# A change to a kernel

A Trainium2 kernel in raw Bass. Each change is traced through the code before it is run; then its result is given, and at the end why.

## The inputs

From the reference program:

~~~python
D_MODEL = 2048
BATCH = 1
SEQ = 256
DEPTH = 1
DEC_BATCH = 8
DEC_SEQ = 8
PAST_LEN = 2048
PAGE_SIZE = 128
NORM_EPS = 1e-6
RWKV_HEAD_DIM = 64
RWKV_WIDTH = D_MODEL // 2
RWKV_HEADS = RWKV_WIDTH // RWKV_HEAD_DIM
W_LORA = 96
A_LORA = 96
G_LORA = 256
RWKV_PROJ = 3 * RWKV_WIDTH + W_LORA + A_LORA + G_LORA
RWKV_GN_EPS = 64e-5
V_DIM = 128
MLA_WIDTH = D_MODEL - RWKV_WIDTH
MLA_HEADS = MLA_WIDTH // V_DIM
Q_LORA = 512
KV_LORA = 256
NOPE_DIM = 128
ROPE_DIM = 64
ROPE_THETA = 10000.0
MLA_SCALE = (NOPE_DIM + ROPE_DIM) ** -0.5
Q_BLOCK = 128
IN_PROJ = RWKV_PROJ + Q_LORA + KV_LORA + ROPE_DIM
MIX_WIDTH = RWKV_WIDTH + MLA_WIDTH
MEM_TOKENS = 256
MEM_HEADS = 4
MEM_HEAD_DIM = 128
MEM_WIDTH = MEM_HEADS * MEM_HEAD_DIM
MEM_SCALE = MEM_HEAD_DIM ** -0.5
N_GROUPS = 4
EXPERTS_PER_GROUP = 8
N_EXPERTS = N_GROUPS * EXPERTS_PER_GROUP
TOP_K = 2
EXPERT_FF = 512
MOE_BLOCK = 128
kernel_name = "hymba_rwkv7_mla_hmoe_step"
F32 = jnp.float32
~~~

The reference program's inputs, by name, type and shape:

~~~text
x_prompt: float32 [1, 256, 2048]
x_sample: float32 [8, 8, 2048]
mem_prompt: float32 [1, 256, 2048]
cache_kv_latent: float32 [1, 160, 128, 256]
cache_k_rope: float32 [1, 160, 128, 64]
cache_mem_k: float32 [1, 8, 256, 4, 128]
cache_mem_v: float32 [1, 8, 256, 4, 128]
state_rwkv: float32 [1, 8, 16, 64, 64]
state_rwkv_shift: float32 [1, 8, 3520]
page_table: int32 [8, 16]
ln_mix_g: float32 [1, 2048]
w_in: float32 [1, 2048, 4352]
rwkv_mu: float32 [1, 3520]
rwkv_w0: float32 [1, 1024]
rwkv_w_w2: float32 [1, 96, 1024]
rwkv_a0: float32 [1, 1024]
rwkv_w_a2: float32 [1, 96, 1024]
rwkv_w_g2: float32 [1, 256, 1024]
rwkv_k_k: float32 [1, 1024]
rwkv_k_a: float32 [1, 1024]
rwkv_r_k: float32 [1, 16, 64]
rwkv_gn_g: float32 [1, 1024]
rwkv_gn_b: float32 [1, 1024]
mla_q_norm_g: float32 [1, 512]
mla_w_qb: float32 [1, 512, 1536]
mla_kv_norm_g: float32 [1, 256]
mla_w_kvb: float32 [1, 256, 2048]
w_out: float32 [1, 2048, 2048]
ln_mem_g: float32 [1, 2048]
mem_norm_g: float32 [1, 2048]
w_mq: float32 [1, 2048, 512]
w_mk: float32 [1, 2048, 512]
w_mv: float32 [1, 2048, 512]
w_mo: float32 [1, 512, 2048]
ln_moe_g: float32 [1, 2048]
w_router_c: float32 [1, 2048, 4]
b_router_c: float32 [1, 4]
w_router_f: float32 [1, 2048, 32]
b_router_f: float32 [1, 32]
w_gate: float32 [1, 32, 2048, 512]
w_up: float32 [1, 32, 2048, 512]
w_down: float32 [1, 32, 512, 2048]
final_norm_g: float32 [2048]
~~~

## The kernel

This version passes the check below. Parts that the changes do not touch are left out, as marked.

~~~python
import math
from contextlib import ExitStack
import concourse.bass as bass
import numpy as np
from concourse import mybir
F32 = mybir.dt.float32
I32 = mybir.dt.int32
ALU = mybir.AluOpType
ACT = mybir.ActivationFunctionType
AX = mybir.AxisListType
D = 2048
DT = D // 128
SEQ, NB, ND = 256, 8, 8
TILE = (128, 128, NB * ND)
T = sum(TILE)
# ... lines 16 to 27 left out
NE = NG * EG
FF = 512
SL = 64
# ... lines 31 to 56 left out
        at, n = TABLE_AT[name]
# ... lines 58 to 94 left out
class Shared:
    def __init__(self):
        self.finished = []
    def semaphore(self, nc, name):
        self.finished.append(nc.alloc_semaphore(name))
        return self.finished[-1]
# ... lines 101 to 108 left out
        at, n = VECTOR_AT[name]
        return self.vectors[:, at:at + n]
    def table(self, name):
        at, n = TABLE_AT[name]
# ... lines 113 to 122 left out
def front_and_project(nc, d, S, outs):
    total = len(IN_TILES)
    MIXED = [s for s, (t, _, _) in enumerate(IN_TILES) if t < 28]
    with ExitStack() as ctx:
        sem = lambda n: S.semaphore(nc, "in_" + n)
        sb = lambda n, s, t=F32: ctx.enter_context(nc.sbuf_tensor(n, s, t))
        ps = lambda n: ctx.enter_context(nc.psum_tensor(n, [128, 512], F32))
        wh0 = sb("w_in_high0", [128, DT, 128], FR); x_ss = sb("x_ss", [128, 3]); x_root = sb("x_root", [128, 3]); x_inv = sb("x_inv", [128, 3])
        one_mu = sb("one_mu", [128, 28]); ends = sb("mix_ends", [128, 2, 9, 14]); one_ka = sb("one_ka", [128, HP]); neg_kk = sb("neg_kk", [128, HP])
        with nc.sbuf_tensor("x_tokens", [128, 3, D], F32) as x, nc.sbuf_tensor("vector_rows", [128, 2, 128], F32) as rows, nc.sbuf_tensor("prev_rows", [8, RPROJ], F32) as prev_rows:
# ... lines 133 to 137 left out
        last = S.st_out[0:126, 0:256]
# ... lines 139 to 144 left out
        sq, nrm, root = part(0, T), part(1, T), part(2, T)
# ... lines 146 to 160 left out
        squares = [S.xh[:, :, :].rearrange("p t n -> p (t n)")[:, D * e:D * e + D] for e in (0, 1, 0)]
# ... lines 162 to 526 left out
CHAIN = [(1, 0), (2, 3), (4, 5), (6, 7)] + [(0, 0)] * 5
# ... lines 528 to 532 left out
    both = lambda m, q, e: [((m, q, h), e) for h in range(2)]
# ... lines 534 to 544 left out
        first, second = CHAIN[c]
# ... lines 546 to 569 left out
def rwkv_heads(nc, d, S, outs, sb):
    with ExitStack() as ctx:
        sem = lambda n: S.semaphore(nc, n)
        ident = S.ident
        X_W, SOLVE_W, TMP_W = 5120, HP * 576, 3840
        names = [("cum", FULL), ("epos", HP * 336), ("bb", FULL), ("tmp", TMP_W), ("einv", FULL), ("X", X_W), ("solve", SOLVE_W), ("st_in", 2048), ("extra", 512)]
        at = {n: sum(w for _, w in names[:i]) for i, (n, _) in enumerate(names)}
        S.arena = sb("rw_arena", [128, sum(w for _, w in names)])
        S.at_X, S.at_solve = at["X"], at["solve"]
# ... lines 579 to 595 left out
        rows = {n: x[:, 0:2048].rearrange("p (m n) -> p m n", n=128) for n, x in tok.items()}
# ... lines 597 to 605 left out
        S.nn = flat("X", 0, 4096).rearrange("p (c j n) -> p c j n", c=NCH, j=HP)
        assert at["epos"] == at["cum"] + FULL and HP * 336 >= 2560 and at["tmp"] == at["bb"] + FULL and FULL + 1536 == 4096
        S.y = y = S.al
# ... lines 609 to 614 left out
        bank = [ctx.enter_context(nc.psum_tensor(f"hb{i}", [128, 512], F32)) for i in range(8)]
# ... lines 616 to 618 left out
        B = lambda n: bank[AT[n] % 8]
# ... lines 620 to 641 left out
        with nc.Block() as block:
# ... lines 643 to 708 left out
            def _(pe):
# ... lines 710 to 953 left out
                for c in range(HP + 1):
                    first, second = CHAIN[c]
# ... lines 956 to 982 left out
            def _(act):
# ... lines 984 to 1048 left out
                def squares(p):
# ... lines 1050 to 1079 left out
            def _(dve):
# ... lines 1081 to 1093 left out
                def evict(n):
# ... lines 1095 to 1100 left out
                    src, halves = B(n)[:, :], lambda x: S.table(x).rearrange("p (z t) -> p z t", z=2).unsqueeze(1).to_broadcast([128, 8, 2, CH])
# ... lines 1102 to 1188 left out
                def invert(p):
                    empty_of(dve, "A", ("gs", p))
                    dve.reciprocal(inv_g[p], inv_g[p]).then_inc(g_inverted, 1)
# ... lines 1192 to 1207 left out
                for c in range(HP + 1):
                    first, second = CHAIN[c]
# ... lines 1210 to 1232 left out
def mla_project(nc, d, S, outs):
    with ExitStack() as ctx:
        sb = lambda n, s, t=F32: ctx.enter_context(nc.sbuf_tensor(n, s, t))
        ps = lambda n, s=(128, 512): ctx.enter_context(nc.psum_tensor(n, list(s), F32))
        sem = lambda n: S.semaphore(nc, n)
# ... lines 1238 to 1242 left out
        squares = S.q_lat[:, 0, 0:6, :]
        bank = [ps(f"p_proj{i}") for i in range(4)]; p_rot = [ps("p_rot0"), ps("p_rot1")]; p_tok = [ps("p_tok0"), ps("p_tok1")]
        qb_in = [sem("qb_in_first"), sem("qb_in_rest")]; kvb_in = sem("kvb_in")
        produced = sem("q_produced"); copied = [sem("q_copied_v"), sem("q_copied_a")]; gained = sem("q_gained"); squared = sem("feature_squared"); sums_made = sem("feature_sums_made"); summed = sem("feature_summed"); rooted = sem("feature_rooted")
        inverted = sem("feature_inverted"); turned_by = sem("rope_scaled"); key_steps = sem("key_steps"); latents = sem("latents_made")
# ... lines 1248 to 1258 left out
        at = {output: k for k, output in enumerate(outputs)}
# ... lines 1260 to 1441 left out
def mla_prompt(nc, d, S):
    with ExitStack() as ctx:
        sb = lambda n, s, t=F32: ctx.enter_context(nc.sbuf_tensor(n, s, t))
        ps = lambda n, s=(128, 1024): ctx.enter_context(nc.psum_tensor(n, list(s), F32))
        sem = lambda n: S.semaphore(nc, n)
# ... lines 1447 to 1453 left out
        with nc.Block() as block:
            @block.sync
            def _(sp):
                sp.wait_ge(q_apart, 2)
                for a in range(4):
                    rows = slice(32 * a, 32 * a + 32)
# ... lines 1460 to 1462 left out
                for a in range(4):
                    rows = slice(32 * a, 32 * a + 32)
# ... lines 1465 to 1468 left out
            def _(pool):
# ... lines 1470 to 1472 left out
                last_row = pool.to_reg(NPHYS * 8 - 1)
# ... lines 1474 to 1554 left out
            def _(act):
                def exponentials(g):
# ... lines 1557 to 1560 left out
                    for x in range(4):
                        act.activation(prob[:, g % 2, x, 0:w], score[:, g % 2, x, 0:w], ACT.Exp, bias=stat[:, 1, g, x:x + 1], scale=MLA_SCALE,
                                       accum_out=stat[:, 2, g, x:x + 1]).then_inc(exped, 1)
# ... lines 1564 to 1572 left out
NBUF = 3
NCB = (KVL + ROPE) // 32
def page_buffers(nc, S, sb):
    S.lat = [sb(f"lat{i}", [128, NPG, KVL]) for i in range(NBUF)]; S.rope = [sb(f"rope{i}", [128, NPG, ROPE]) for i in range(NBUF)]
    S.key_turned = S.semaphore(nc, "k_turned")
    S.lat_in = [S.semaphore(nc, f"lat_in{i}") for i in range(NBUF)]; S.rope_in = [S.semaphore(nc, f"rope_in{i}") for i in range(NBUF)]
def first_keys(S, c):
    home, at = (S.lat[NBUF - 1], 512 * c) if c < 8 else (S.rope[NBUF - 1], 512 * (c - 8))
# ... lines 1581 to 1584 left out
def gather_pages(pool, d, S, b, last_row):
    for cache, dst, signal in ((d['cache_kv_latent'][0], S.lat, S.lat_in), (d['cache_k_rope'][0], S.rope, S.rope_in)):
        pool.indirect_dma_start(out=dst[b % NBUF][:, :, :].rearrange("p k n -> p (k n)"), out_offset=None, in_=cache.rearrange("i (r k) n -> (i r) (k n)", r=8),
                                in_offset=bass.IndirectOffsetOnAxis(ap=S.page_rows[:, b:b + 1], axis=0), bounds_check=last_row, oob_is_err=False).then_inc(signal[b % NBUF], 16)
def mla_sample(nc, d, S):
    with ExitStack() as ctx:
        sb = lambda n, s, t=F32: ctx.enter_context(nc.sbuf_tensor(n, s, t))
        ps = lambda n, s=(128, 512): ctx.enter_context(nc.psum_tensor(n, list(s), F32))
        sem = lambda n: S.semaphore(nc, n)
# ... lines 1594 to 1603 left out
        with nc.Block() as block:
# ... lines 1605 to 1609 left out
            def _(pool):
                last_row = pool.to_reg(NPHYS * 8 - 1)
# ... lines 1612 to 1766 left out
def heads_out(nc, d, S):
    w = d['w_out'][0].rearrange("(t p) n -> p t n", p=128)
    with ExitStack() as ctx:
        sem = lambda n: S.semaphore(nc, "ho_" + n)
        sb = lambda n, s, t=F32: ctx.enter_context(nc.sbuf_tensor("ho_" + n, s, t))
        ps = lambda n: ctx.enter_context(nc.psum_tensor("ho_" + n, [128, 512], F32))
# ... lines 1773 to 1856 left out
def memory_in(nc, d, S, outs):
# ... lines 1858 to 1860 left out
    with ExitStack() as ctx:
        sb = lambda n, s, t=F32: ctx.enter_context(nc.sbuf_tensor(n, s, t))
        sem = lambda n: S.semaphore(nc, "mi_" + n)
# ... lines 1864 to 1868 left out
        squares = spare[:, D:D + 4 * T]; total, part = squares[:, 0:2 * T], squares[:, 2 * T:4 * T]
        mem_k = spare[:, D + 4 * T:D + 4 * T + 1024].rearrange("p (i n) -> p i n", i=2); x_root, x_inv = (spare[:, D + 4 * T + 1024 + T * i:D + 4 * T + 1024 + T * i + T] for i in range(2))
        mem_ss = sb("mem_ss", [128, 2, 2]); mem_sum = sb("mem_sum", [128, 2]); mem_root = sb("mem_root", [128, 2]); mem_inv = sb("mem_inv", [128, 2])
        bank = [ctx.enter_context(nc.psum_tensor(f"mi_bank{i}", [128, 512], F32)) for i in range(8)]
# ... lines 1873 to 2069 left out
def memory_attend(nc, d, S):
    with ExitStack() as ctx:
        sb = lambda n, s, t=F32: ctx.enter_context(nc.sbuf_tensor(n, s, t))
        ps = lambda n, s=(128, 1024): ctx.enter_context(nc.psum_tensor(n, list(s), F32))
        sem = lambda n: S.semaphore(nc, n)
# ... lines 2075 to 2081 left out
        S.wmo_in = [sem(f"wmo_in{i}") for i in range(4)]
# ... lines 2083 to 2235 left out
STILLS = (10, 21)
RING = NE - len(STILLS)
HALF = NE // 2
def load_still(sp, d, S, g, k):
    before = sum(n for _, _, n in S.still_parts[g][:k])
    at, first, n = S.still_parts[g][k]
    sp.dma_start(at[:, FF * first:FF * first + FF * n], w_granule(d, 4 + g % 2, STILLS[g // 2])[:, FF * before:FF * before + FF * n]).then_inc(S.still_in[g], 16)
def still_tile(S, g, t):
    for at, first, n in S.still_parts[g]:
# ... lines 2245 to 2247 left out
def memory_out_and_route(nc, d, S):
    T = S.T
    with ExitStack() as ctx:
        sb = lambda n, s, t=F32: ctx.enter_context(nc.sbuf_tensor(n, s, t))
        ps = lambda n, s=(128, 512): ctx.enter_context(nc.psum_tensor(n, list(s), F32))
        sem = lambda n: S.semaphore(nc, n)
        w_out = [out_weights(S), sb("w_mo", [128, MEMH, D // 2])]
        w_router, bias, xT, ident = S.w_router, S.router_bias, S.xT, S.ident
        x2 = [S.w[4][:, 0:D], S.w[4][:, D:2 * D], S.w[5][:, 0:D]]; gains = S.w[5][:, D:2 * D]
        w_gained = sb("w_router_gained", [128, DT, NG + NE]); logitsT = sb("logits_T", [NG + NE, T])
        squares = S.tables_sb[:, TABLE_AT["centre"][0] + MEMH * T:TABLE_AT["centre"][0] + MEMH * T + 3 * 512].rearrange("p (i n) -> p i n", i=3); ss = sb("x2_ss", [128, 3, 4]); ssum = sb("x2_ssum", [128, 3]); root = sb("x2_root", [128, 3]); inv = sb("x2_inv", [128, 3]); early_root = sb("early_root", [128, 1])
# ... lines 2259 to 2267 left out
        sel = sb("sel", [128, 3, NE])
        valid = sb("valid", [128, 3])
        before = S.tables_sb[:, TABLE_W - 128:TABLE_W]
# ... lines 2271 to 2286 left out
        with nc.Block() as block:
# ... lines 2288 to 2314 left out
            def _(pool):
# ... lines 2316 to 2349 left out
                for i in range(3):
                    pool.tensor_scalar(S.row_of[:, i, :, 0], sel[:, i, :], 0.0, token[:, i:i + 1], ALU.mult, ALU.add).then_inc(rows_made, 1)
            @block.tensor
            def _(pe):
# ... lines 2354 to 2389 left out
                for i, n in enumerate(TILE):
                    for ii in range(i):
                        pe.matmul(p_pos[:, 32 * i:32 * i + 32], ones, sel[:, ii, :], start=(ii == 0), stop=False)
                    mm = pe.matmul(p_pos[:, 32 * i:32 * i + 32], before[:, :], sel[:, i, :], start=(i == 0), stop=True)
                mm.then_inc(positions, 1)
                for i in range(3):
                    mm = pe.matmul(p_count[:, 0:NE], ones, sel[:, i, :], start=(i == 0), stop=(i == 2))
                mm.then_inc(counted, 1)
                unread(p_turn[4], 1)
            @block.scalar
            def _(act):
# ... lines 2401 to 2407 left out
                def square_rows(use):
# ... lines 2409 to 2413 left out
                    act.activation(squares[0:n, i, :], p_turn[use % 5][0:n, :], ACT.Square, accum_out=ss[0:n, i, q:q + 1]).then_inc(turn_squared, 1)
# ... lines 2415 to 2422 left out
                act.activation(root[:, :], ssum[:, :], ACT.Sqrt, bias=S.eps[:, :], scale=1.0 / D).then_inc(rooted, 1)
# ... lines 2424 to 2426 left out
                act.wait_ge(inverted, 1)
                for i, n in enumerate(TILE):
# ... lines 2429 to 2432 left out
                    act.activation(S.h3[0:n, i, :, :], S.h3[0:n, i, :, :], ACT.Copy, scale=inv[0:n, i:i + 1]).then_inc(h3_scaled, 1)
            @block.vector
            def _(dve):
# ... lines 2436 to 2443 left out
                dve.tensor_tensor(w_gained[:, :, :], w_router[:, :, :], S.vec("ln_moe").unsqueeze(2).to_broadcast([128, DT, NG + NE]), ALU.mult).then_inc(gained, 1)
# ... lines 2445 to 2457 left out
                dve.tensor_reduce(ssum[:, :], ss[:, :, :], AX.X, ALU.add).then_inc(summed, 1)
                dve.wait_ge(rooted, 1)
                dve.reciprocal(inv[:, :], root[:, :]).then_inc(inverted, 1)
                dve.wait_ge(inverted, 1)
# ... lines 2462 to 2488 left out
                dve.tensor_tensor(sel[:, :, :].rearrange("p a (g e) -> p a g e", g=NG), hot4, spread(hot), ALU.mult).then_inc(sel_ready, 1)
# ... lines 2490 to 2505 left out
                step(dve.scalar_tensor_tensor(S.pos_of[:, :, 0:NE], p_pos[:, 0:96].rearrange("p (a e) -> p a e", a=3), 1.0, sel[:, :, :], ALU.add, ALU.mult))
# ... lines 2507 to 2509 left out
def experts(nc, d, S, outs, ident):
    with ExitStack() as ctx:
        sb = lambda n, s, t=F32: ctx.enter_context(nc.sbuf_tensor(n, s, t))
        ps = lambda n, s=(128, 512): ctx.enter_context(nc.psum_tensor(n, list(s), F32))
        sem = lambda n: S.semaphore(nc, n)
        sel = sb("slot_sel", [128, 3, 2 * SL]); rowf = sb("rowf", [128, 1]); weight = sb("slot_weight", [128, 1]); row = sb("row", [128, 1], I32)
        xg = sb("xg", [128, 8, 128])
        xgT = sb("xgT", [128, 8, 2, SL])
        act_g = sb("act_g", [128, FF // 2]); hid = sb("hid", [128, FF // 2])
        hidT = sb("hidT", [128, 2, 2, SL])
        y = sb("y_slots", [128, D // 2])
        w_still = sb("w_still", [128, 5 * FF])
        p_xg = ps("p_xg", (128, 1024)); p_xgT = ps("p_xgT", (128, 1024)); p_g = ps("p_g"); p_u = ps("p_u"); p_y = ps("p_y", (128, 1024))
        w = S.w
        w_free = [sem(f"w_free{g}") for g in range(6)]
        w_in = S.w_in
        sel_made = sem("sel_made"); gathered = [sem("gathered_first"), sem("gathered_last")]; rows_found = sem("rows_found")
        xg_v = sem("xg_v"); xg_a = sem("xg_a"); xgT_done = sem("xgT_done"); xgT_v = sem("xgT_v"); xgT_a = sem("xgT_a")
# ... lines 2528 to 2538 stand in the diff
            with eng.If(most < SL + 1):
                end(0)
            with eng.Else():
                with eng.Fori(1, SLOTS_MAX // SL) as r:
                    body(r)
                end(SLOTS_MAX // SL - 1)
            eng.nop()
        with nc.Block() as block:
            @block.sync
            def _(sp):
                def load(g, e, r, unused=0):
                    sp.wait_ge(w_free[g], NE * r + e - unused)
                    sp.dma_start(w[g][:, :], w_granule(d, g, e)).then_inc(w_in[g], 16)
                def body(r):
                    if not isinstance(r, int):
                        for g in range(6):
                            load(g, 0, r)
                    first = 1
                    for still in STILLS:
                        with sp.Fori(first, still) as e:
# ... lines 2559 to 2563 left out
                            load(g, still + 1, r, 1)
                        for g in range(4):
                            load(g, still + 1, r)
                        if isinstance(r, int) and first == 1:
                            most = largest(sp)
                        first = still + 2
# ... lines 2570 to 2577 stand in the diff
                S.still_parts[3].append((w_still, 0, 5))
                load_still(sp, d, S, 2, 2)
                load_still(sp, d, S, 3, 0)
                load_still(sp, d, S, 3, 1)
                def end(last):
# ... lines 2583 to 2600 stand in the diff
                def gather(b):
                    for i in range(3):
                        for h in range(2):
                            mm = pe.matmul(p_xg[SL * h:SL * h + SL, 512 * b:512 * b + 512], sel[:, i, SL * h:SL * h + SL],
                                           S.h3[:, i, 8 * h + 4 * b:8 * h + 4 * b + 4, :].rearrange("k t p -> k (t p)"),
                                           start=(i == 0), stop=(i == 2))
                    mm.then_inc(gathered[b], 1)
                def find_rows(k):
                    for i in range(3):
                        mm = pe.matmul(p_g[:, 256:260], sel[:, i, :], S.row_of[:, i, bass.ds(k, 1), :].rearrange("k e c -> k (e c)"),
                                       start=(i == 0), stop=(i == 2))
                    mm.then_inc(rows_found, 1)
                def turn_tokens(n):
                    pe.wait_ge(xg_v, n)
                    pe.wait_ge(xg_a, n)
                    for t in range(8):
                        mm = pe.transpose(p_xgT[:, 128 * t:128 * t + 128], xg[:, t, :], ident[:, :])
                    mm.then_inc(xgT_done, 1)
                def turn_hidden(n):
                    pe.wait_ge(hid_done, n)
# ... lines 2621 to 2630 stand in the diff
                            for h in range(2):
                                mm = pe.matmul(acc[SL * h:SL * h + SL, 0:FF // 2], xgT[:, t, g // 2, :], w[g][:, FF * t + FF // 2 * h:FF * t + FF // 2 * h + FF // 2],
                                               start=(g < 2 and t == 0), stop=(g >= 2 and t == 7))
                        mm.then_inc(w_free[g], 1)
                def down(g, r, e, skipped):
                    still = isinstance(e, int) and e in STILLS
                    kept = 2 * STILLS.index(e) + g if still else 0
# ... lines 2638 to 2641 left out
                    for j in range(2):
                        for b in range(2):
                            for h in range(2):
                                t = 4 * j + 2 * h + b
                                tile = still_tile(S, kept, t) if still else w[4 + g][:, 512 * t:512 * t + 512]
                                mm = pe.matmul(p_y[SL * h:SL * h + SL, 512 * b:512 * b + 512], hidT[:, j, g, :], tile,
                                               start=(g == 0 and j == 0), stop=(g == 1 and j == 1))
                    mm.then_inc(w_free[4 + g], 1)
                def body(r):
                    if isinstance(r, int):
                        pe.wait_ge(w_in[0], 16)
                        pe.matmul(p_y[:, 0:512], ident[:, :], w[0][:, 0:512], start=True, stop=True)
# ... lines 2654 to 2658 left out
                    def expert(e, skipped=0):
                        n = NE * r + e + 1
                        up(n)
# ... lines 2662 to 2671 left out
                    first = 0
                    for skipped, still in enumerate(STILLS):
                        with pe.Fori(first, still) as e:
                            expert(e, skipped)
                        expert(still)
                        if isinstance(r, int) and first == 0:
                            most = largest(pe)
                        first = still + 1
# ... lines 2680 to 2715 stand in the diff
                slot_shift = S.shift[:, 0:1]
                def select(k):
                    slots = S.slot_of[:, :].rearrange("p (q s) -> p q s", s=2)[:, bass.ds(k, SL), :].rearrange("p q s -> p (q s)")
                    for i in range(3):
                        ins = dve.tensor_scalar(sel[:, i, :], slots, slot_shift, S.pos_of[:, i, bass.ds(k, 1)], ALU.add, ALU.is_equal)
                    ins.then_inc(sel_made, 1)
                def copy_xg(n):
                    dve.wait_ge(gathered[0], n)
                    dve.tensor_copy(xg[:, 0:4, :].rearrange("p t q -> p (t q)"), p_xg[:, 0:512]).then_inc(xg_v, 1)
                def copy_rows(n):
                    dve.wait_ge(rows_found, n)
                    dve.tensor_scalar(rowf[:, :], p_g[:, 257:258], S.no_row[:, :], None, ALU.mult).then_inc(row_sum, 1)
                    dve.wait_ge(row_sum, 3 * n - 2)
                    dve.scalar_tensor_tensor(rowf[:, :], p_g[:, 256:257], S.row_base[:, :], rowf[:, :], ALU.add, ALU.subtract).then_inc(row_sum, 1)
                    dve.tensor_copy(weight[:, :], p_g[:, 258:259]).then_inc(row_sum, 1)
                def copy_xgT(n):
                    dve.wait_ge(xgT_done, n)
                    dve.tensor_copy(xgT[:, 0:4, :, :].rearrange("p t h s -> p (t h s)"), p_xgT[:, 0:512]).then_inc(xgT_v, 1)
                def hidden(n):
                    dve.wait_ge(y_free, n)
                    dve.wait_ge(row_sum, 3 * n)
                    dve.tensor_copy(row[:, :], rowf[:, :]).then_inc(row_made, 1)
                    dve.wait_ge(silu_done, n)
                    dve.scalar_tensor_tensor(hid[:, :].rearrange("s (k p) -> s p k", k=2), p_u[:, 0:FF // 2].rearrange("s (p k) -> s p k", k=2), weight[:, :],
                                             act_g[:, :].rearrange("s (p k) -> s p k", k=2), ALU.mult, ALU.mult).then_inc(hid_done, 1)
                def copy_hidT(n):
                    dve.wait_ge(hid_turned, n)
                    dve.tensor_copy(hidT[:, :, :, :].rearrange("p j h s -> p (j h s)"), p_xgT[:, 0:256]).then_inc(hidT_done, 1)
                def copy_y(n):
                    dve.wait_ge(w_free[5], n)
                    dve.tensor_copy(y[:, 0:512], p_y[:, 0:512]).then_inc(y_v, 1)
                def body(r):
                    if isinstance(r, int):
# ... lines 2749 to 2754 stand in the diff
                    copy_xg(NE * r + 1)
                    copy_rows(NE * r + 1)
                    copy_xgT(NE * r + 1)
                    def expert(e):
                        n = NE * r + e + 1
# ... lines 2760 to 2764 left out
                        copy_xgT(n + 1)
                        copy_y(n)
                    with dve.Fori(0, HALF) as e:
                        expert(e)
                    most = largest(dve) if isinstance(r, int) else None
# ... lines 2770 to 2807 stand in the diff
                def copy_xg(n):
                    act.wait_ge(gathered[1], n)
                    act.copy(xg[:, 4:8, :].rearrange("p t q -> p (t q)"), p_xg[:, 512:1024]).then_inc(xg_a, 1)
                def copy_xgT(n):
                    act.wait_ge(xgT_done, n)
                    act.copy(xgT[:, 4:8, :, :].rearrange("p t h s -> p (t h s)"), p_xgT[:, 512:1024]).then_inc(xgT_a, 1)
                def silu(n):
                    act.activation(act_g[:, :], p_g[:, 0:FF // 2], ACT.Silu).then_inc(silu_done, 1)
                def copy_y(n):
# ... lines 2817 to 2822 stand in the diff
                        silu(n)
                        copy_xg(n + 1)
                        copy_xgT(n + 1)
                        copy_y(n)
                    with act.Fori(0, HALF) as e:
                        act.wait_ge(w_free[3], NE * r + e + 1)
                        rest(NE * r + e + 1)
                    most = largest(act) if isinstance(r, int) else None
                    with act.Fori(HALF, NE - 1) as e:
# ... lines 2832 to 2855 stand in the diff
                last_row = pool.to_reg(2 * T - 1)
                pool.nop().then_inc(y_free, 1)
                def scatter(n):
                    pool.wait_ge(row_made, n)
                    pool.wait_ge(y_v, n)
                    pool.wait_ge(y_a, n)
                    pool.nop(nofuse=True)
                    pool.indirect_dma_start(out=halves, out_offset=bass.IndirectOffsetOnAxis(ap=row[:, 0:1], axis=0),
                                            in_=y[:, :], in_offset=None, bounds_check=last_row, oob_is_err=False, compute_op=ALU.add).then_inc(y_out, 16)
                    pool.wait_ge(y_out, 16 * n)
                    pool.nop().then_inc(y_free, 1)
                def body(r):
                    if not isinstance(r, int):
                        scatter(NE * r)
                    with pool.Fori(0, HALF) as e:
                        scatter(NE * r + e + 1)
                    most = largest(pool) if isinstance(r, int) else None
                    with pool.Fori(HALF, NE - 1) as e:
                        scatter(NE * r + e + 1)
# ... lines 2875 to 2880 stand in the diff
        sb = lambda n, s, t=F32: ctx.enter_context(nc.sbuf_tensor(n, s, t))
        sem = lambda n: ctx.enter_context(nc.semaphore(n))
        S = Shared()
        S.T = T
        S.x2_dram = nc.dram_tensor("x2_dram", [T, D], F32).ap()
        S.last_dram = nc.dram_tensor("last_dram", [126, 256], F32).ap()
        S.xT_dram = nc.dram_tensor("xT_dram", [128, DT * T], F32).ap()
        S.tables_sb = sb("tables_sb", [128, TABLE_W]); S.vectors = sb("vectors", [128, 256]); S.eps = sb("eps", [128, 1])
        S.ident = S.table("ident")
        S.slot_of = sb("slot_of", [128, 3 * SL]); S.no_row = sb("no_row", [128, 1]); S.row_base = sb("row_base", [128, 1]); S.row_of = sb("row_of", [128, 3, NE, 4])
        S.pos_of = sb("pos_of", [128, 3, NE + 1]); S.most = sb("most", [128, 1], I32); S.shift = sb("shift", [128, 1])
        S.shifted = sem("shifted"); S.w_in = [sem(f"w_in_e{g}") for g in range(6)]
        low = sb("low", [128, 3 * D]); S.low_row = low
        at = [0]
        def part(n, *shape):
            size = math.prod(shape)
            out = low[0:n, at[0]:at[0] + size]
            at[0] += size
            assert at[0] <= 3 * D
            return out.rearrange("p (a b) -> p a b", a=shape[0]) if len(shape) == 2 else out
        S.qa, S.kv, S.kr, S.k, S.sg, S.st_out = part(128, 4, T), part(128, 2, T), part(64, T), part(128, 8, T), part(128, 2, T), part(128, 512)
        at[0] = 0
        S.mem_kT, S.mem_v, S.mem_q = part(128, MEMH, MEM), part(128, 2, 512), part(128, MEMH, T)
        S.mem_o = S.tables_sb[:, TABLE_AT["centre"][0]:TABLE_AT["centre"][0] + MEMH * T].rearrange("p (h n) -> p h n", h=MEMH)
        S.o_lat = low[:, 0:2 * MH * T].rearrange("p (c h n) -> p c h n", c=2, h=MH)
        S.probT_s = low[:, 2 * MH * T:2 * MH * T + 1024].rearrange("p (j n) -> p j n", j=8)
        S.h3 = low[:, :].rearrange("p (i t q) -> p i t q", i=3, t=DT)
        with ExitStack() as c1:
# ... lines 2909 to 2911 left out
            with ExitStack() as c2:
# ... lines 2913 to 2915 left out
                with ExitStack() as c3:
                    sb3 = lambda n, s, t=F32: c3.enter_context(nc.sbuf_tensor(n, s, t))
                    S.xh, S.xl = sb3("x_high", [128, DT, T], FR), sb3("x_low", [128, DT, T], FR); S.raw = [sb3(f"w_in_raw{i}", [128, DT, 128]) for i in range(RAWS)]
                    S.prev = sb3("mix_prev", [128, 28, NB]); S.raw_in = [S.semaphore(nc, f"raw_in{i}") for i in range(RAWS)]
# ... lines 2920 to 2929 left out
            S.q_lat = cq.enter_context(nc.sbuf_tensor("q_lat", [128, 2, MH, T], F32))
            with ExitStack() as c2:
# ... lines 2932 to 2935 left out
                with ExitStack() as c3:
                    S.qn = c3.enter_context(nc.sbuf_tensor("qn", [128, 4, T], F32)); S.w_qb = c3.enter_context(nc.sbuf_tensor("w_qb", [128, 4, MH * (NOPE + ROPE)], F32))
                    mla_project(nc, d, S, outs)
                at = TABLE_AT["centre"][0]
                assert at + D <= TABLE_AT["cos"][0] and at + 3 * NB * 64 <= TABLE_AT["after64"][0]
                late_table = S.tables_sb[:, at:at + D]
# ... lines 2942 to 2955 left out
            memory_in(nc, d, S, outs)
            with ExitStack() as c2:
                S.mem_k_s = c2.enter_context(nc.sbuf_tensor("mem_k_s", [128, NB, 2, 512], F32))
                memory_attend(nc, d, S)
            S.w = [sb1(f"w_expert{g}", [128, 4096]) for g in range(6)]
            mix_row, x_row = S.mix[:, :, :].rearrange("p t n -> p (t n)"), S.xT[:, :, :].rearrange("p t n -> p (t n)")
            table_row = S.tables_sb[:, TABLE_AT["headsum"][0]:TABLE_W]
            S.still_parts = [[(mix_row, 0, 8)], [(x_row, 0, 5), (x_row, 5, 2), (x_row, 7, 1)], [(mix_row, 8, 2), (x_row, 8, 2), (table_row, 0, 4)], [(table_row, 4, 3)]]
# ... lines 2964 to 2971 stand in the diff
def kernel(**inputs):
    import concourse.bacc as _bacc
    from concourse.bass_utils import run_bass_kernel_spmd as _run
    nc = _bacc.Bacc("TRN2", target_bir_lowering=False, num_devices=1)
    arrays, d = {}, {}
    for name, value in list(inputs.items()) + [("tables", tables())]:
        a = np.ascontiguousarray(value)
        arrays[f"in_{name}_dram"] = a
        d[name] = nc.dram_tensor(f"in_{name}_dram", a.shape, mybir.dt.from_np(a.dtype), kind="ExternalInput").ap()
    outs = [nc.dram_tensor(f"out_{i}_dram", shape, F32, kind="ExternalOutput").ap() for i, shape in enumerate(OUTPUTS)]
    build(nc, d, outs)
    results = _run(nc, [arrays], core_ids=[0]).results[0]
    return tuple(results[f"out_{i}_dram"] for i in range(len(OUTPUTS)))
~~~

## The check

Each version is built for the chip and then run in the instruction-level simulator with its race detector on. The run must end, and the outputs must be finite and agree with the reference within bounds. A version can fail by a data race, a semaphore race, a deadlock, NaN or inf, wrong values, a read of memory that it has not written, or a refusal by the build. The simulator fills memory that was never written with NaN and refuses most reads of bytes that still belong to an earlier tile.

## Change 1, to the kernel above

~~~diff
--- before.py
+++ after.py
@@ -2528,11 +2528,14 @@
         gate_up = sem("gate_up"); silu_done = sem("silu_done"); hid_done = sem("hid_done"); hid_turned = sem("hid_turned")
         hidT_done = sem("hidT_done"); y_done = sem("y_done"); y_v = sem("y_v"); y_a = sem("y_a"); y_out = sem("y_out"); y_free = sem("y_free")
         halves = S.x2_dram.rearrange("t (h n) -> (t h) n", h=2)
-        row_sum = sem("row_sum"); row_made = sem("row_made"); sel_turned = sem("sel_turned"); scattered = sem("scattered"); last_added = sem("last_added"); y_kept = sem("y_kept")
-        selT = xg[:, 0:3, :]; into = [(p_xgT[:, 0:512], p_xgT[:, 512:1024], p_xg[:, 0:512], p_xg[:, 512:1024]), (p_g, p_u, p_y[:, 0:512], p_y[:, 512:1024])]
-        into.append((p_xgT[:, 0:512], p_xgT[:, 512:1024])); pair_sum = p_xg[:, 0:1]; pairs_summed = sem("final_pairs_summed")
-        ss = sb("final_ss", [128, 3, 4]); x = S.final_x; squares = S.w[1][:, 0:D]; out = [S.w[3][:, 0:D], S.w[4][:, 0:D], S.w[5][:, 0:D // 2]]
-        squared = sem("final_squared"); root = sem("final_root"); inverted = sem("final_inverted"); ready = sem("out_ready"); stored = sem("stored")
+        row_sum = sem("row_sum"); row_made = sem("row_made"); y_kept = sem("y_kept")
+        g_rows = xg[:, :, :].rearrange("p t q -> p (t q)"); g_in = sem("final_g_in"); ones_set = sem("final_ones"); g_spread = sem("final_g_spread"); g_kept = sem("final_g_kept"); g_folded = sem("final_g_folded"); g_times = sem("final_g_times")
+        g_parts = [(0, 0, 512, p_xg[:, 0:512]), (0, 512, 512, p_xg[:, 512:1024]), (64, 0, 512, p_xgT[:, 512:1024]), (64, 512, 256, p_xgT[:, 256:512]), (64, 768, 256, p_g[:, 256:512])]
+        ss = sb("final_ss", [128, 4, 4]); x = S.final_x; g_full, g_fold, slot_x = S.final_g; xs_in = sem("final_slots_in"); slot_added = sem("final_slot_added"); index = sb("final_index", [128, 1], I32); indexed = sem("final_indexed")
+        squares = [S.w[1][:, 0:D], S.w[1][:, 0:D], S.w[1][:, 0:D // 2], S.w[1][:, D:D + D // 2]]; out = [S.w[3][:, 0:D], S.w[0][:, 0:D], S.w[2][:, 0:D // 2], S.w[2][:, D // 2:D]]
+        pair_sum = [None, None, p_u[:, 0:1], p_u[:, 1:2]]; pairs_summed = sem("final_pairs_summed")
+        squared = sem("final_squared"); root = sem("final_root"); inverted = sem("final_inverted"); ready = sem("out_ready"); second_ready = sem("out_second_ready")
+        stored = [sem("prompt_stored"), sem("samples_stored")]; slots_stored = sem("slots_stored")
         largest = lambda eng: eng.value_load(S.most[0:1, 0:1], min_val=1, max_val=SLOTS_MAX)
         def rounds(eng, body, end):
             most = body(0)
@@ -2570,8 +2573,6 @@
                     with sp.Fori(first, NE) as e:
                         for g in range(6):
                             load(g, e, r)
-                    for g in range(4):
-                        sp.wait_ge(w_free[g], NE * r + NE)
                     sp.nop(nofuse=True)
                     if isinstance(r, int):
                         return most
@@ -2583,18 +2584,19 @@
                     sp.wait_ge(w_free[5], NE * last + STILLS[-1] + 1)
                     sp.wait_ge(y_kept, 1)
                     for i in range(2):
-                        sp.dma_start(S.final_x[i], S.x2_dram[128 * i:128 * i + 128, :]).then_inc(S.final_in[i], 16)
+                        sp.dma_start(x[i], S.x2_dram[128 * i:128 * i + 128, :]).then_inc(S.final_in[i], 16)
                     for h in range(2):
-                        sp.dma_start(S.final_x[2][64 * h:64 * h + 64, :], S.x2_dram[SEQ:T, D // 2 * h:D // 2 * h + D // 2]).then_inc(S.final_in[2], 16)
-                    sp.dma_start(S.final_g, d['final_norm_g'].unsqueeze(0).to_broadcast([128, D])).then_inc(S.final_g_in, 16)
+                        sp.dma_start(x[2][64 * h:64 * h + 64, :], S.x2_dram[SEQ:T, D // 2 * h:D // 2 * h + D // 2]).then_inc(S.final_in[2], 16)
+                    sp.wait_ge(ready, 1)
+                    sp.dma_start(outs[0][0, 0:128, :], out[0]).then_inc(stored[0], 16)
+                    sp.wait_ge(ready, 2)
                     for h in range(2):
-                        sp.dma_start(S.final_g_halves[64 * h:64 * h + 64, :], d['final_norm_g'][D // 2 * h:D // 2 * h + D // 2].unsqueeze(0).to_broadcast([64, D // 2])).then_inc(S.final_g_in, 16)
-                    for i in range(2):
-                        sp.wait_ge(ready, i + 1)
-                        sp.dma_start(outs[0][0, 128 * i:128 * i + 128, :], out[i]).then_inc(stored, 16)
-                    sp.wait_ge(ready, 3)
-                    sp.dma_start(outs[1].rearrange("b t n -> (b t) n")[:, 0:D // 2], out[2][0:64, :]).then_inc(stored, 16)
-                    sp.wait_ge(stored, 64)
+                        sp.dma_start(outs[1].rearrange("b t n -> (b t) n")[:, D // 2 * h:D // 2 * h + D // 2], out[2][64 * h:64 * h + 64, :]).then_inc(stored[1], 16)
+                    sp.wait_ge(second_ready, 1)
+                    sp.dma_start(outs[0][0, 128:256, :], out[1]).then_inc(stored[0], 16)
+                    for kind in range(2):
+                        sp.wait_ge(stored[kind], 32)
+                    sp.wait_ge(slots_stored, 32)
                 rounds(sp, body, end)
             @block.tensor
             def _(pe):
@@ -2621,10 +2623,18 @@
                     for j in range(2):
                         mm = pe.transpose(p_xgT[:, 128 * j:128 * j + 128], hid[:, 128 * j:128 * j + 128], ident[:, :])
                     mm.then_inc(hid_turned, 1)
-                def up(n):
+                def spread_gain(n):
+                    pe.wait_ge(g_in, 32 * n)
+                    pe.wait_ge(ones_set, n)
+                    for at, first, width, bank in g_parts:
+                        mm = pe.matmul(bank, sel[at:at + 1, 0, :], g_rows[at:at + 1, first:first + width], start=True, stop=True)
+                    mm.then_inc(g_spread, 1)
+                def up(n, last=None):
                     pe.wait_ge(xgT_v, n)
                     pe.wait_ge(xgT_a, n)
                     for g in range(4):
+                        if g == 3 and last is not None:
+                            spread_gain(last)
                         pe.wait_ge(w_in[g], 16 * n)
                         acc = (p_g, p_u)[g % 2]
                         for t in range(8):
@@ -2680,36 +2690,23 @@
                     with pe.Fori(first, NE - 1) as e:
                         expert(e, len(STILLS))
                     n = NE * r + NE
-                    for i in range(3):
-                        mm = pe.transpose(p_xg[:, 128 * i:128 * i + 128], sel[:, i, :], ident[:, :])
-                    mm.then_inc(sel_turned, 1)
-                    up(n)
+                    up(n, r + 1)
                     turn_hidden(n)
                     pe.wait_ge(hidT_done, n)
                     pe.wait_ge(y_free, n)
                     down(0, r, NE - 1, len(STILLS))
                     down(1, r, NE - 1, len(STILLS))
-                    pe.wait_ge(y_v, n)
-                    pe.wait_ge(y_a, n)
                     pe.nop(nofuse=True)
                     if isinstance(r, int):
                         return most
                 def end(last):
-                    for i in range(2):
-                        for b in range(2):
-                            for h in range(2):
-                                hh = slice(SL * h, SL * h + SL)
-                                pe.matmul(into[i][2 * b + h][:, :], selT[hh, i, :], y[hh, 512 * b:512 * b + 512], start=True, stop=True).then_inc(scattered, 1)
-                    for b in range(2):
-                        pe.wait_ge(last_added, 1 + b)
+                    pe.wait_ge(hid_done, NE * (last + 1))
+                    for i in (2, 3):
+                        pe.wait_ge(squared, i + 1)
                         for h in range(2):
-                            hh = slice(SL * h, SL * h + SL)
-                            pe.matmul(into[2][b][hh, :], selT[hh, 2, 0:64], y[hh, 512 * b:512 * b + 512], start=True, stop=True).then_inc(scattered, 1)
-                    pe.wait_ge(squared, 3)
-                    for h in range(2):
-                        for k in range(2):
-                            ins = pe.matmul(pair_sum[64 * h:64 * h + 64, :], ident[:, 64 * k:64 * k + 64], ss[:, 2, 0:1], start=(k == 0), stop=(k == 1))
-                    ins.then_inc(pairs_summed, 1)
+                            for k in range(2):
+                                ins = pe.matmul(pair_sum[i][64 * h:64 * h + 64, :], ident[:, 64 * k:64 * k + 64], ss[:, i, 0:1], start=(k == 0), stop=(k == 1))
+                        ins.then_inc(pairs_summed, 1)
                 rounds(pe, body, end)
             @block.vector
             def _(dve):
@@ -2749,6 +2746,7 @@
                         dve.memset(S.shift[:, :], 0.0).then_inc(S.shifted, 1)
                         dve.wait_ge(S.shifted, 1)
                     else:
+                        copy_y(NE * r)
                         dve.tensor_scalar(S.shift[:, :], S.shift[:, :], float(SL), None, ALU.add).then_inc(S.shifted, 1)
                         dve.wait_ge(S.shifted, r + 1)
                     select(0)
@@ -2770,38 +2768,46 @@
                     with dve.Fori(HALF, NE - 1) as e:
                         expert(e)
                     n = NE * r + NE
-                    dve.wait_ge(sel_turned, r + 1)
-                    dve.tensor_copy(selT.rearrange("p i q -> p (i q)"), p_xg[:, 0:384])
+                    dve.memset(sel[:, 0, :], 1.0).then_inc(ones_set, 1)
                     hidden(n)
                     copy_hidT(n)
-                    copy_y(n)
                     return most
-                def add_last(i):
-                    dve.wait_ge(S.final_in[i], 16)
+                def keep_gain(last):
+                    dve.wait_ge(w_free[5], NE * last + STILLS[-1] + 1)
+                    dve.wait_ge(g_spread, last + 1)
+                    dve.tensor_copy(g_full[:, 0:1024], p_xg[:, :]).then_inc(g_kept, 1)
+                def index_samples():
+                    dve.tensor_scalar(rowf[:, :], rowf[:, :], float(2 * SEQ), float(4 * T), ALU.is_lt, ALU.mult).then_inc(indexed, 1)
+                    dve.wait_ge(indexed, 1)
+                    dve.tensor_copy(index[:, :], rowf[:, :]).then_inc(indexed, 1)
+                    dve.wait_ge(indexed, 2)
+                    dve.tensor_tensor(index[:, :], index[:, :], row[:, :], ALU.add).then_inc(indexed, 1)
+                    dve.wait_ge(indexed, 3)
+                    dve.tensor_scalar(index[:, :], index[:, :], -2 * SEQ, None, ALU.add).then_inc(indexed, 1)
+                def add_slots(last):
+                    dve.wait_ge(xs_in, 16)
+                    dve.wait_ge(w_free[5], NE * (last + 1))
                     for b in range(2):
-                        for h in range(2):
-                            dve.wait_ge(scattered, 4 * i + 2 * b + h + 1)
-                            o = x[i][:, 1024 * h + 512 * b:1024 * h + 512 * b + 512]
-                            dve.tensor_tensor(o, o, into[i][2 * b + h][:, :], ALU.add).then_inc(last_added, 1)
-                def add_halves():
-                    dve.wait_ge(S.final_in[2], 32)
-                    for b in range(2):
-                        dve.wait_ge(scattered, 8 + 2 * b + 2)
-                        o = x[2][:, 512 * b:512 * b + 512]
-                        dve.tensor_tensor(o, o, into[2][b], ALU.add).then_inc(last_added, 1)
-                def scale(i):
+                        o = slot_x[:, 512 * b:512 * b + 512]
+                        dve.tensor_tensor(o, o, p_y[:, 512 * b:512 * b + 512], ALU.add).then_inc(slot_added, 1)
+                def invert(i):
                     dve.wait_ge(root, i + 1)
                     dve.reciprocal(ss[:, i, 2:3], ss[:, i, 1:2]).then_inc(inverted, 1)
+                def scale(i, rows, gain):
+                    invert(i)
                     dve.wait_ge(inverted, i + 1)
-                    dve.wait_ge(S.final_g_in, 48)
-                    dve.scalar_tensor_tensor(out[i], x[i], ss[:, i, 2:3], S.final_g if i < 2 else S.final_g_halves, ALU.mult, ALU.mult).then_inc(ready, 1)
+                    dve.scalar_tensor_tensor(out[i], rows, ss[:, i, 2:3], gain, ALU.mult, ALU.mult).then_inc(ready, 1)
                 def end(last):
-                    add_last(0)
-                    add_last(1)
-                    add_halves()
-                    scale(0)
-                    scale(1)
-                    scale(2)
+                    keep_gain(last)
+                    index_samples()
+                    dve.wait_ge(g_kept, 3)
+                    scale(0, x[0], g_full)
+                    add_slots(last)
+                    dve.wait_ge(g_folded, 2)
+                    invert(1)
+                    scale(2, x[2], g_fold)
+                    dve.wait_ge(slot_added, 2)
+                    scale(3, slot_x, g_fold)
                 rounds(dve, body, end)
             @block.scalar
             def _(act):
@@ -2817,6 +2823,8 @@
                     act.wait_ge(w_free[5], n)
                     act.copy(y[:, 512:1024], p_y[:, 512:1024]).then_inc(y_a, 1)
                 def body(r):
+                    if not isinstance(r, int):
+                        copy_y(NE * r)
                     copy_xg(NE * r + 1)
                     copy_xgT(NE * r + 1)
                     def rest(n):
@@ -2832,24 +2840,39 @@
                         act.wait_ge(w_free[3], NE * r + e + 1)
                         rest(NE * r + e + 1)
                     n = NE * r + NE
+                    act.wait_ge(xgT_done, n)
+                    for h in range(2):
+                        act.dma_start(g_rows[64 * h:64 * h + 1, :], d['final_norm_g'].unsqueeze(0)[:, D // 2 * h:D // 2 * h + D // 2]).then_inc(g_in, 16)
                     act.wait_ge(w_free[3], n)
                     silu(n)
                     act.activation(ss[:, 0, 3:4], S.eps[:, :], ACT.Sqrt)
-                    copy_y(n)
                     return most
                 def end(last):
-                    for i in range(3):
-                        act.wait_ge(last_added, (4, 8, 10)[i])
-                        if i:
-                            act.wait_ge(squared, i)
-                        act.activation(squares[:, 0:x[i].shape[-1]], x[i], ACT.Square, accum_out=ss[:, i, 0:1]).then_inc(squared, 1)
+                    act.wait_ge(w_free[5], NE * last + STILLS[-1] + 1)
+                    act.wait_ge(g_spread, last + 1)
+                    act.copy(g_full[:, 1536:1792], p_xgT[:, 256:512])
+                    act.copy(g_full[:, 1024:1536], p_xgT[:, 512:1024]).then_inc(g_kept, 1)
+                    act.copy(g_full[:, 1792:2048], p_g[:, 256:512]).then_inc(g_kept, 1)
+                    def square_root(i, rows):
+                        act.activation(squares[i], rows, ACT.Square, accum_out=ss[:, i, 0:1]).then_inc(squared, 1)
                         if i < 2:
                             act.wait_ge(squared, i + 1)
                         else:
-                            act.wait_ge(pairs_summed, 1)
-                        act.activation(ss[:, i, 1:2], ss[:, i, 0:1] if i < 2 else pair_sum, ACT.Sqrt, bias=S.eps[:, :], scale=1.0 / D).then_inc(root, 1)
-                    act.wait_ge(ready, 3)
-                    act.dma_start(outs[1].rearrange("b t n -> (b t) n")[:, D // 2:D], out[2][64:128, :]).then_inc(stored, 16)
+                            act.wait_ge(pairs_summed, i - 1)
+                        act.activation(ss[:, i, 1:2], ss[:, i, 0:1] if i < 2 else pair_sum[i], ACT.Sqrt, bias=S.eps[:, :], scale=1.0 / D).then_inc(root, 1)
+                    act.wait_ge(S.final_in[0], 16)
+                    square_root(0, x[0])
+                    act.wait_ge(S.final_in[1], 16)
+                    act.wait_ge(squared, 1)
+                    square_root(1, x[1])
+                    act.wait_ge(S.final_in[2], 32)
+                    act.wait_ge(squared, 2)
+                    square_root(2, x[2])
+                    act.wait_ge(g_times, 1)
+                    act.wait_ge(inverted, 2)
+                    act.activation(out[1], out[1], ACT.Copy, scale=ss[:, 1, 2:3]).then_inc(second_ready, 1)
+                    act.wait_ge(slot_added, 2)
+                    square_root(3, slot_x)
                 rounds(act, body, end)
             @block.gpsimd
             def _(pool):
@@ -2875,6 +2898,27 @@
                     return most
                 def end(last):
                     pool.nop().then_inc(y_kept, 1)
+                    pool.wait_ge(w_free[5], NE * last + STILLS[-1] + 1)
+                    pool.wait_ge(row_made, NE * (last + 1))
+                    pool.indirect_dma_start(out=slot_x, out_offset=None, in_=halves, in_offset=bass.IndirectOffsetOnAxis(ap=row[:, 0:1], axis=0),
+                                            bounds_check=last_row, oob_is_err=False).then_inc(xs_in, 16)
+                    pool.wait_ge(g_kept, 3)
+                    for h in range(2):
+                        pool.tensor_copy(g_fold[64 * h:64 * h + 64, :], g_full[64 * h:64 * h + 64, D // 2 * h:D // 2 * h + D // 2]).then_inc(g_folded, 1)
+                    pool.wait_ge(g_folded, 2)
+                    pool.wait_ge(w_free[3], NE * (last + 1))
+                    pool.wait_ge(S.final_in[1], 16)
+                    pool.tensor_tensor(out[1], x[1], g_full, ALU.mult).then_inc(g_times, 1)
+                    last_prompt, last_sample = pool.to_reg(2 * SEQ - 1), pool.to_reg(2 * NB * ND - 1)
+                    pool.wait_ge(g_times, 1)
+                    pool.wait_ge(ready, 3)
+                    pool.wait_ge(indexed, 4)
+                    pool.wait_ge(stored[1], 32)
+                    pool.indirect_dma_start(out=outs[1].rearrange("b t (h n) -> (b t h) n", h=2), out_offset=bass.IndirectOffsetOnAxis(ap=index[:, 0:1], axis=0),
+                                            in_=out[3], in_offset=None, bounds_check=last_sample, oob_is_err=False).then_inc(slots_stored, 16)
+                    pool.wait_ge(stored[0], 32)
+                    pool.indirect_dma_start(out=outs[0].rearrange("o s (h n) -> (o s h) n", h=2), out_offset=bass.IndirectOffsetOnAxis(ap=row[:, 0:1], axis=0),
+                                            in_=out[3], in_offset=None, bounds_check=last_prompt, oob_is_err=False).then_inc(slots_stored, 16)
                 rounds(pool, body, end)
 def build(nc, d, outs):
     with ExitStack() as ctx:
@@ -2964,8 +3008,8 @@
             S.still_in = [sem(f"w_still_in{g}") for g in range(4)]
             memory_out_and_route(nc, d, S)
             S.final_x = [mix_row[:, 0:D], mix_row[:, D:2 * D], mix_row[:, 2 * D:2 * D + D // 2]]
-            S.final_g = x_row[:, 0:D]; S.final_g_halves = x_row[:, D:D + D // 2]
-            S.final_g_in = S.semaphore(nc, "final_g_in"); S.final_in = [S.semaphore(nc, f"final_in{i}") for i in range(3)]
+            S.final_g = [x_row[:, 0:D], x_row[:, D:D + D // 2], x_row[:, D + D // 2:2 * D]]
+            S.final_in = [S.semaphore(nc, f"final_in{i}") for i in range(3)]
             experts(nc, d, S, outs, S.ident)
 OUTPUTS = [(1, SEQ, D), (NB, ND, D), (1, 1, SEQ, KVL), (1, 1, SEQ, ROPE), (1, 1, MEM, MEMH, 128), (1, 1, MEM, MEMH, 128), (1, 1, 2 * HP, HD, HD),
            (1, 1, RPROJ), (1, NB, ND, KVL), (1, NB, ND, ROPE), (1, NB, 2 * HP, HD, HD), (1, NB, RPROJ)]
~~~

### Trace

1. Hunks.
- H1: new semaphores; `g_rows` views `xg`; `g_parts` names `p_xg` (both banks), `p_xgT[:, 512:1024]`, `p_xgT[:, 256:512]`, `p_g[:, 256:512]`; `ss` [128,4,4]; `index`; `out` in `w[3]`, `w[0]`, `w[2]`; `pair_sum` in `p_u[:, 0:2]`.
- H2: SP body drops `wait_ge(w_free[g], NE*r+NE)`.
- H3: SP `end`: gain loads removed; stores wait on `ready`, `second_ready`.
- H4: PE `spread_gain`, called in `up` at g=3.
- H5: PE drops the `sel` transposes, the `y_v`/`y_a` waits, the scatter matmuls; pair sums for i=2,3.
- H6, H8: `copy_y(NE*r)` moves to the next round (DVE, ACT).
- H7: DVE memset of `sel[:,0,:]`, `keep_gain`, `index_samples`, `add_slots`, `invert`.
- H9: ACT DMAs into `g_rows`; new ACT `end`.
- H10: Pool `end`: gather into `slot_x`, fold, multiply, two scatters.
- H11: `S.final_g` becomes three parts of `x_row`.

Numbers: NE=32, n=32, last=0, r=0.

2. Build legality. The largest new SBUF tensor is `index`, 4 bytes per partition; no PSUM tensor is added. Pool touches only SBUF and DRAM. `add_slots` has one PSUM input. The gain DMA is fp32 to fp32. Each output of `spread_gain` lies inside one bank. Operand starts are partitions 0 and 64, equal for `sel[at:at+1]` and `g_rows[at:at+1]`. No illegal operand is found.

3. DMA into `g_rows`. It overwrites `xg` rows 0 and 64 after `act.wait_ge(xgT_done, n)`, which follows the transposes that read `xg`, which waited on `xg_v`/`xg_a` ≥ 32. PE waits `g_in` ≥ 32·1, both DMAs. Ordered.

4. Memset of `sel[:,0,:]`. The old wait `sel_turned` is gone. PE reads `sel` in `gather(0)`, `gather(1)`, `find_rows`. DVE in `expert(30)` runs `copy_xgT(32)`, waiting `xgT_done` ≥ 32. `turn_tokens(32)` waited `xg_a` ≥ 32, which follows `gathered[1]`. `copy_rows(32)` is in left-out lines; `hidden(32)` waits `row_sum` ≥ 96, so it runs in the loop, before the memset, and it waits `rows_found`. The last `select` writes precede the PE reads and so precede the memset. Closed.

5. `spread_gain` writes. `p_xg` readers `copy_xg(32)`: covered by `turn_tokens`' waits. `p_xgT` readers: `up` waits `xgT_v`, `xgT_a` ≥ 32. `p_g[:, 256:259]` is read by `copy_rows(32)`, whose writes `hidden` needs; its reads precede the memset on DVE's in-order queue, and `ones_set` follows. This rests on same-engine read-then-signal order; the third `row_sum` read is not waited on before the memset, a possible weak point.

6. Does the fifth part break the gate accumulation? The g=0 and g=2 groups in `p_g[:, 0:256]` are complete at g=2 (`stop=(g >= 2 and t == 7)`); g=3 goes to `p_u`. The Trainium skill, "PSUM — Partial Sum Buffer", states that `first_mm` clears bits and leaves data. `start=True` on `p_g` comes after the last gate matmul, so the gate stands. `silu(32)` waits `w_free[3]` ≥ 32, raised after the spread. No collision there.

7. Row tiles. The same page says writes from different row tiles into one bank must be kept apart. Parts at row 0 write `p_xg`; parts at row 64 write `p_xgT` bank 1, bank 0 and `p_g`. Part five follows full-array gate matmuls into `p_g` and precedes `turn_hidden`'s transposes into `p_xgT` bank 0 behind `hid_done`. These are a one-row tile against a full array, not two tiles of one mode; a residual risk, not a shown fault.

8. Bank 0 of `p_xgT` in ACT `end`. ACT runs `act.copy(g_full[:, 1536:1792], p_xgT[:, 256:512])`. Columns 256:512 fp32 lie in the same 2 KiB bank as `p_xgT[:, 0:256]`. PE writes 0:256 in `turn_hidden(32)`; DVE reads it in `copy_hidT(32)`. What orders ACT's copy against them?
- ACT's waits: `w_free[5]` ≥ 0+21+1 = 22, long met; `g_spread` ≥ 1, raised before g=3.
- ACT's earlier instructions: `silu(32)`, then a Sqrt of `S.eps`. The old `copy_y(n)` with its `w_free[5]` ≥ 32 wait is removed, so ACT no longer waits for `down`.
- PE: `turn_hidden(32)` waits only `hid_done` ≥ 32. `hid_done` comes from DVE `hidden(32)`, which waits `y_free`, `row_sum`, `silu_done`. None follows ACT's copy, which is issued after `silu` and carries no increment; `g_kept` is waited on only in DVE and Pool `end`, after `copy_hidT`.
- Could `rounds` order them? It is a branch on `most` per engine, with no semaphore.
So after `silu_done`, ACT reads bank 0 on all 128 partitions, while DVE's `hidden` then PE's transposes into bank 0 follow with no edge either way. ACT has a Sqrt first, from another table set than Silu, so a table load delays the copy into the very window of the transposes and `copy_hidT`. The page's rule is to guard by bank and quadrant, not by address; disjoint columns still collide. This pair is unordered on every schedule.

9. Other banks read in `end`. `p_xgT[:, 512:1024]` and `p_g[:, 256:512]`: after `g_spread`, no later PE write in round 0; `silu` is the same engine. `keep_gain` reads `p_xg` after `g_spread`. `pair_sum` in `p_u`: PE waits `hid_done` ≥ 32 after DVE's read of `p_u`. `pair_sum[3]` is written after `squared` ≥ 4; ACT's Sqrt of `pair_sum[2]` precedes that Square on ACT's queue. `add_slots` reads `p_y` after `w_free[5]` ≥ 32.

10. Weight buffers reused. `out[0]` in `w[3]`: written after `root` ≥ 1, behind ACT's `w_free[3]` ≥ 32 wait; matmuls complete in order, so `w[0..3]` are read. `squares` in `w[1]`: same wait. `out[1]` in `w[0]`: Pool waits `w_free[3]` ≥ 32. H2's dropped waits guarded nothing SP now writes: `x` lies in `mix_row`, guarded by `w_free[5]` ≥ 22, as are `g_full` and `slot_x` in `x_row`.

11. Counts. `ready`: scale 0, 2, 3 give 1, 2, 3. `inverted`: 1, 2, 3, 4 in order 0, 1, 2, 3, matching `i + 1`. `g_kept` 3, `stored[k]` 32, `slots_stored` 32, `pairs_summed` waits 1 and 2, `indexed` 4. Cycle test: ACT's `out[1]` needs `g_times` and `inverted` ≥ 2; `invert(1)` follows `add_slots`, needing `xs_in` and `down`, independent of ACT. Pool waits `stored[0]` ≥ 32, needing `second_ready`, which does not need Pool's scatters. No deadlock. `g_kept` is raised by two engines but waited only at its full value.

12. `index_samples` overwrites `rowf` after `hidden`'s copy to `row` with no wait on `row_made`; `keep_gain` lies between on the same queue. Possible flag, same letter. `slot_x` rows skipped by the bounds check hold older finite `x_row` data, and are skipped again on scatter.

13. Weighing. Nothing points to a refusal, hang or miscount. Step 8 is an unordered use of one PSUM bank by ACT against PE and DVE, present on every schedule and likely overlapping in time. Steps 5, 7 and 12 are lesser and of the same kind. The forecast is a data race, a bank conflict on bank 0 of `p_xgT`.

Verdict before the run: it fails with a data race (chance of passing: 22 in 100).

### Result

The version failed with a data race.

~~~text
PsumBankConflict: PSUM bank conflict (core 0): PE WRITE(p_xgT) and the earlier Activation READ(p_xgT) both use PSUM bank 2, partitions 0-31, and nothing orders them: the earlier instruction is Activation instruction #741 and engine PE is only synchronized with Activation instructions through #739.
Prior Instruction I-13463 : ACT TensorCopy wait:S[final_g_spread]>=1 out=[dt.float32@xT_again_set+1536:[[5120, 128], [1, 256]]] in=[dt.float32@p_xgT_set+256:[[1024, 128], [1, 256]]] 
Current Instruction I-12071 :  PE Matmult wait:S[hid_done]>=32 out=[dt.float32@p_xgT_set:[[1024, 128], [1, 128]]] in=[dt.float32@tables_sb_set:[[3712, 128], [1, 128]], dt.float32@hid_set:[[256, 128], [1, 128]]] start_tensor_calc=True stop_tensor_calc=True is_transpose=True tile_size=(128, 128) tile_position=(0, 0) 
~~~

## Trying a fix

Step 8 found it: Activation's read, I-13463, is `act.copy(g_full[:, 1536:1792], p_xgT[:, 256:512])`, and PE's write, I-12071 behind `hid_done` 32, is a transpose of `turn_hidden(32)`. Waiting for `hidT_done` puts the copy after that write and after DVE's read in `copy_hidT`.

~~~diff
--- before.py
+++ after.py
@@ -2851,4 +2851,5 @@
                     act.wait_ge(w_free[5], NE * last + STILLS[-1] + 1)
                     act.wait_ge(g_spread, last + 1)
+                    act.wait_ge(hidT_done, NE * (last + 1))
                     act.copy(g_full[:, 1536:1792], p_xgT[:, 256:512])
                     act.copy(g_full[:, 1024:1536], p_xgT[:, 512:1024]).then_inc(g_kept, 1)
~~~

`hidT_done` reaches `NE * (last + 1)` only after `copy_hidT`, hence after the transposes, and no later line of `end` writes that bank. The chain needs `silu`, which ACT issues earlier, so no cycle appears. The transposes leave columns 256:512 in place, as repeated transposes into one bank already rely on. Counts stay the same. The remaining risk is another fault hidden behind the first, in left-out lines or the indirect stores. Chance of passing: 80 in 100.

The patched version failed with a data race.

~~~text
RaceCondition: Serialization hazard (Pool instruction with Q7 core 4 reading SBUF partitions 64-79 then Pool instruction with Q7 core 0 reading SBUF partitions 64-79): the earlier instruction completes at semaphore $240 >= 16 and engine Pool has only waited for $240 >= 0 when the current instruction issues; two Q7 cores both reading, or both writing, the same 16 SBUF partitions at the same time can corrupt data and hang the Pool engine (seen on trn2 hardware). Make the Pool engine wait for the earlier instruction's completion before it issues the current one.
Earlier instruction:
[cut]
~~~

### A second try, on top of the first

The first fault is gone; one it hid now shows. The message is cut before either instruction's text. A Pool instruction whose core 0 reads partitions 64-79 starts at partition 64: `pool.tensor_copy(g_fold[64 * h:64 * h + 64, :], ...)` with h=1. The earlier one maps 64-79 to core 4, so it starts at partition 0, and completes at `$240 >= 16`: that fits the gather into `slot_x`, reading `row[:, 0:1]` and adding 16 to `xs_in`. Only DVE waits for `xs_in`; Pool has waited for 0, and `g_kept` 3 does not imply it. The change's new Pool `end` set it off. Pool must wait for 16 before the fold. The later multiply already waits for `g_folded` 2, and the h=0 copy keeps to partitions 0-63.

~~~diff
--- before.py
+++ after.py
@@ -2905,4 +2905,5 @@
                                             bounds_check=last_row, oob_is_err=False).then_inc(xs_in, 16)
                     pool.wait_ge(g_kept, 3)
+                    pool.wait_ge(xs_in, 16)
                     for h in range(2):
                         pool.tensor_copy(g_fold[64 * h:64 * h + 64, :], g_full[64 * h:64 * h + 64, D // 2 * h:D // 2 * h + D // 2]).then_inc(g_folded, 1)
~~~

The gather raises `xs_in` by 16 once per run, so the wait at 16 means it has completed before the partition-64 copy starts. The gather depends on nothing that follows on Pool, so no cycle arises. After the fold, the multiply and the two scatters start at partition 0 behind `g_folded` 2, keeping one core per partition group. What remains is a third hidden fault, perhaps in the final scatters or values. Chance of passing: 82 in 100.

The patched version passed the check.

The passing run confirms both waits together; the first wait alone had already cleared the bank report. No chip ran it. Both waits cure their faults. They order a little more than the faults need: `hidT_done` also holds back ACT's copies from `p_xgT[:, 512:1024]` and `p_g[:, 256:512]`, which need no such edge, and `xs_in` also holds the h=0 fold. Nothing the change set out to do is undone.

## Why change 1 failed

The Trainium skill, "PSUM — Partial Sum Buffer", keeps two engines apart per bank and quadrant; overlap on a chip raises a collision error, and the reader mostly gets wrong data. Before the change, ACT did not touch `p_xgT` after its last `copy_xgT`. Pool's cores are counted from an operand's start partition, so two Pool instructions that read the same 16 partitions from different starts use two cores on them, and the second needs a wait on the first's completion or an explicit drain between them. Here the gather starts at partition 0 and the h=1 copy at partition 64. The message is cut before it names them; the patch that passed, whose one new line on Pool is the wait for `xs_in`, bears that reading out. Before the change, each scatter waited for its own `y_out`.

The trace in hindsight. Step 8 decided the first fault. No step compared the start partitions of Pool's instructions in `end`, so the second was missed. Two steps hold a false clause that did not change the verdict. Step 7 calls the gate matmuls full-array, but each takes `xgT[:, t, g // 2, :]`, 128 rows by 64 columns, and writes 64 partitions. Step 11 calls the path to `invert(1)` independent of ACT, but `invert(1)` waits `root` ≥ 2, and `down` follows `silu_done` through `hid_done`; it does not need ACT's later scaling of `out[1]`, so there is still no deadlock. Step 8's second pair, ACT's copy against DVE's `copy_hidT`, was not reported and is ordered by the same wait. Its claim that a table load delays the copy was not run. Step 4 inferred the place of `copy_rows(32)`, in left-out lines, from the wait in `hidden(32)`. The doubt of step 5 falls: DVE's queue is in order and the report counts an engine's instructions in order, so PE's wait for `ones_set` also covers DVE's earlier read of `p_g`. The doubt of step 7 was not reported in the patched version, which passed; on a chip it was not run. The doubt of step 12 falls: `copy_hidT` waits `hid_turned`, which follows `hid_done`, raised after the copy to `row`.

To carry over. When a change parks new data in unused columns of a PSUM tensor, work out which 512-column bank they fall in. Then list every other engine's access to that bank in the same 32-partition quadrants, both before and after the new accesses in the program, and find a chain of semaphore waits that orders each pair. Where two Pool instructions both read, or both write, the same 16 partitions through operands with different start partitions, look for a wait on the earlier one's completion between them.
